# A change to a kernel

A Trainium2 kernel in raw Bass. Each change is traced through the code before it is run; then its result is given, and at the end why.

## The inputs

From the reference program:

~~~python
D_MODEL = 1024
BATCH = 1
SEQ = 256
DEPTH = 1
D_MIX = D_MODEL
EPS = 1e-6
NEG = -1e30
FORCE = 1e6
F_FLOOR = 1e-30
NSA_HEADS = 8
NSA_KV_GROUPS = 2
NSA_HD = 64
CMP_LEN = 32
CMP_STRIDE = 16
CMP_HID = 256
SEL_BLOCK = 64
SEL_TOPK = 16
SEL_QBLOCK = 32
WINDOW = 512
WIN_QBLOCK = 128
HG_HEADS = 4
HG_DK = 128
HG_DV = 128
HG_CHUNK = 64
D_FF = 2752
NSA_WIDTH = NSA_HEADS * NSA_HD
HG_WIDTH = HG_HEADS * HG_DV
KV_W = NSA_KV_GROUPS * NSA_HD
IN_SIZES = (NSA_WIDTH, KV_W, KV_W, KV_W, KV_W, KV_W, KV_W, NSA_HEADS * 3,
            HG_HEADS * HG_DK, HG_HEADS * HG_DK, HG_WIDTH, HG_WIDTH)
IN_COLS = sum(IN_SIZES)
IN_SPLITS = tuple(int(v) for v in np.cumsum(IN_SIZES)[:-1])
DEPTH_2 = 2
N_A = DEPTH_2 // 2
N_B = DEPTH_2 - N_A
PLE_DIM = 256
FOX_HEADS = 16
FOX_HEAD_DIM = D_MODEL // FOX_HEADS
FOX_IN = 3 * D_MODEL + FOX_HEADS
FOX_GATE_BIAS = 3.0
MLA_HEADS = 16
QK_NOPE_DIM = 128
QK_ROPE_DIM = 64
V_HEAD_DIM = 128
Q_LORA_RANK = 384
KV_LORA_RANK = 256
ROPE_THETA = 10000.0
def setup_inputs(seed=0):
    out = dict(first_inputs(seed))
    for name, value in second_inputs(seed + 1).items():
        if name != "x":
            out[name + "_2"] = value
    return out
def setup_inputs(seed=0):
    import zlib
    import numpy as np
    out = dict(_drawn_inputs(seed))
    spreads = {}
    factors = {'ffn1_norm': 5.764,
     'mix_norm': 4.595,
     'cmp_pos_k': 8.0,
     'cmp_pos_v': 22.148,
     'hgrn_out_norm': 7.341,
     'ffn2_norm': 8.0,
     'final_norm': 2.926,
     'ple_b_gate_2': 8.0,
     'fox_b_f_2': 44.448,
     'mla_q_norm_2': 8.0,
     'kv_norm_2': 8.0}
    for name, (base, spread) in spreads.items():
        noise = np.random.default_rng([zlib.crc32(name.encode()), seed]).standard_normal(out[name].shape)
        drawn = base * np.exp(spread * noise) if base else spread * noise
        out[name] = __import__('jax').numpy.asarray(drawn.astype(out[name].dtype))
    for name, factor in factors.items():
        out[name] = (out[name] * factor).astype(out[name].dtype)
    return out
~~~

## The kernel

This version passes the check below. Parts that the changes do not touch are left out, as marked.

~~~python
from contextlib import ExitStack
import numpy as np
import concourse.bass as bass
from concourse import mybir
F32 = mybir.dt.float32
F32R = mybir.dt.float32r
U32 = mybir.dt.uint32
ALU = mybir.AluOpType
ACTF = mybir.ActivationFunctionType
AX_X = mybir.AxisListType.X
P = 128
SEQ = 256
TB = SEQ // P
D = 1024
KD = D // P
# ... lines 16 to 20 left out
GU = KD * 2 * P
# ... lines 22 to 25 left out
CMP_LEN = 32
STRIDE = 16
NB = SEQ // STRIDE - 1
# ... lines 29 to 42 left out
CHUNK = 3072
RAW_SLOTS = 4
# ... lines 45 to 51 left out
def const_table():
# ... lines 53 to 64 left out
    end = np.arange(NB) * STRIDE + CMP_LEN - 1
    away = tok[:, :, None] - end[None, None, :]
# ... lines 67 to 78 left out
class Line:
# ... lines 80 to 82 left out
    def wait_ge(self, sem, value):
        if value > self.seen.get(id(sem), 0):
            self.engine.wait_ge(sem, value)
            self.seen[id(sem)] = value
class Own:
    def __init__(self, line, sem):
        self.line, self.sem, self.n = line, sem, 0
    def step(self, instruction):
        instruction.then_inc(self.sem, 1)
        self.n += 1
        return self.n
    def wait(self, n):
        self.line.wait_ge(self.sem, n)
class Chunk:
    def __init__(self, name, source, cols, cuts, by_pool, at):
        self.name, self.source, self.cols, self.at = name, source, cols, at
        self.pieces = cuts if name == "mla_up" else list(zip(cuts, cuts[1:]))
        self.by_pool = by_pool
        self.packed = False
        self.apart = name in ("fox_v", "hg_g") and at == 1
        self.slot = self.landed = self.pair = self.before = None
        self.hi_at = self.lo_at = self.pool_at = None
def weight_stream(t):
    def cuts(name, i, cols):
        part = lambda n: tuple(cols * j // n for j in range(n + 1))
        if name.startswith("ffn"):
            if i:
                return (0, GU // 2, GU, FF_COLS)
            if name in ("ffn_c", "ffn_d", "ffn_e", "ffn_f"):
                return (0, GU // 2, GU, FF_COLS)
            return (0, GU // 4, GU // 2, 3 * GU // 4, GU, FF_COLS)
        if name == "nsa_a":
            return (0, GU // 2, GU, cols)
        if name in ("ple0_g1", "ple1_g1") and i == 0:
            return (0, GU // 2, GU, cols)
        if (name == "fox_qk" and i >= 2) or (name == "fox_o1" and i == 0):
            return part(4)
        if name == "mla_up":
            queries = [(4 * P * k, 4 * P * k + 3 * P) for k in range(QL // P)]
            at = 4 * QL
            return queries + [(at, at + 384), (at + 384, at + 768), (at + 768, cols)]
        if name == "mla_o1" and i == 0:
            return part(6)
        return (0, cols // 4 * 2, cols)
# ... lines 127 to 133 stand in the diff
    behind_cmp = {("hg_fq", 2): 0, ("hg_fq", 3): 1, ("hg_v", 0): 2, ("hg_v", 1): 3}
    for name in ("ffn_a", "hg_g", "nsa_v", "hg_fq", "hg_v", "nsa_b", "nsa_c", "w_out1", "w_out2",
                 "ffn_b", "ffn_c", "fox_v", "fox_qk", "fox_o1", "fox_o2", "ffn_d", "ple0_p",
                 "ple0_g1", "ple0_g2", "ffn_e", "kv_down1", "kv_down2", "mla_dq", "mla_up", "mla_o1", "mla_o2",
                 "ffn_f", "ple1_p", "ple1_g1", "ple1_g2"):
        for i in range(t[name].shape[0]):
# ... lines 140 to 145 left out
            take(name, i)
            chunks[-1].packed = name in ("ffn_a", "ffn_b") and i == FF_TILES - 1
    landed = [0] * RAW_SLOTS
    split, paired = [], []
    for i, c in enumerate(chunks):
        c.slot = i % RAW_SLOTS
        landed[c.slot] += 16
        c.landed = landed[c.slot]
        if not c.pieces:
            continue
        split.append(i)
        if c.apart:
            continue
        c.pair = len(paired) % 2
        c.before = paired[-2] if len(paired) >= 2 else None
        paired.append(i)
    order = [(i, j) for i in split for j in range(len(chunks[i].pieces))]
    for name in FFN:
        at = first[name]
# ... lines 165 to 167 left out
    for apart, behind in ((place["hg_g", 1], first["nsa_a"]), (place["fox_v", 1], place["fox_f", 0])):
        at = order.index((behind, 0))
        for piece in range(2):
            order.remove((apart, piece))
            order.insert(at + piece, (apart, piece))
    hi = lo = pool = 0
    for i, c in enumerate(chunks):
        c.hi_at, c.lo_at, c.pool_at = ([0] * len(c.pieces) for _ in range(3))
# ... lines 176 to 182 stand in the diff
        c.hi_at[j], c.lo_at[j], c.pool_at[j] = hi, lo, pool
    return chunks, first, place
HELD = (4, 4, 4, 4, 4, 4)
HELD_AT = 29824
FFN = ("ffn_a", "ffn_b", "ffn_c", "ffn_d", "ffn_e", "ffn_f")
# ... lines 188 to 194 left out
def build(nc, t, out):
    with ExitStack() as ctx:
        def sb(name, shape, dt=F32, on=ctx):
            return on.enter_context(nc.sbuf_tensor(name, shape, dt))
        def sem(name):
# ... lines 200 to 205 stand in the diff
            sem(n) for n in ("gains_landed", "ident_landed", "const_landed", "small_landed"))
        out_gain_landed, cmp_landed, kvq_landed, ple_landed, out_landed = (
            sem(n) for n in ("out_gain_landed", "cmp_landed", "kvq_landed", "ple_landed", "out_landed"))
        cum_out_landed, cum_in_landed = sem("cum_out_landed"), sem("cum_in_landed")
        w_hi_made, w_lo_made, w_lo_pool_made = sem("w_hi_made"), sem("w_lo_made"), sem("w_lo_pool_made")
        out_used = sem("out_used")
        acc_made, added, squared, rooted, normed, turned, xT_hi_made, xT_lo_made, x_scaled = (
# ... lines 213 to 218 stand in the diff
        raw = [sb(f"w_raw{i}", [P, CHUNK]) for i in range(RAW_SLOTS)]
        w_hi = [sb(f"w_hi{i}", [P, CHUNK], F32R) for i in range(2)]
        w_lo = [sb(f"w_lo{i}", [P, CHUNK], F32R) for i in range(2)]
        x = sb("x", [P, TB, D])
        xn = sb("xn", [P, TB, D])
# ... lines 224 to 227 left out
        gains = sb("gains", [P, 2 * D])
        const = sb("const", [P, N_CONST])
        sig = [sb(f"ff_silu{i}", [P, SEQ]) for i in range(2)]
# ... lines 231 to 235 left out
        with ExitStack() as held:
            sb("held_below", [P, HELD_AT // 4], on=held)
            held_hi, held_lo = (sb(f"held_w_{n}", [P, 2, D], F32R, held) for n in ("hi", "lo"))
# ... lines 239 to 244 left out
        rstd = sb("rstd", [P, TB])
        expo = sb("minus_half", [P, 1])
        small = sb("small", [P, 64])
        psum = [ctx.enter_context(nc.psum_tensor(f"bank{i}", [P, 512], F32)) for i in range(8)]
        def cst(name, rows=P):
            a, n = CONST_COLS[name]
            return const[0:rows, a:a + n]
# ... lines 252 to 257 stand in the diff
            return slice(b * P, (b + 1) * P)
        def downs_signalled(f):
            return sum(FF_TILES - n for n in HELD[:f])
        def freed(i, upto):
            c = chunks[i]
            at = c.at
            if c.name in FFN:
                f = FFN.index(c.name)
                if upto <= GU:
# ... lines 267 to 281 left out
        def is_held(c, piece):
            return c.name in FFN and HELD[FFN.index(c.name)] > 2 and c.at >= FF_TILES - 2 and c.pieces[piece][0] >= GU
        def is_ahead(c, piece):
            return c.name in ("ffn_d", "ffn_e", "ffn_f") and c.at == 0 and c.pieces[piece][1] <= GU
# ... lines 286 to 291 left out
        def split_views(c, piece):
            a, b = c.pieces[piece]
            if c.packed and b <= GU:
                units = raw[c.slot][:, a:b].rearrange("p (g u) -> p g u", u=P)[:, :, 0:64]
                return units, [w[c.pair][:, a // 2:b // 2].rearrange("p (g u) -> p g u", u=64) for w in (w_hi, w_lo)]
            if is_held(c, piece):
                return raw[c.slot][:, a:b], [w[:, c.at % 2, :] for w in (held_hi, held_lo)]
            if c.apart:
                return raw[c.slot][:, a:b], [w[:, a:b] for w in apart_views(c)]
            if is_ahead(c, piece):
                return raw[c.slot][:, a:b], [w[:, a:b] for w in ahead_views(c)]
            return raw[c.slot][:, a:b], [w[c.pair][:, a:b] for w in (w_hi, w_lo)]
# ... lines 304 to 310 stand in the diff
                    act.wait_ge(acc_made, 4 * FFN_NORM[f - 1])
                if FFN_INPUT[f] in BY_FIRST_BLOCK:
                    act.wait_ge(gate_up_made, FF_TILES * f + 1)
            elif is_ahead(c, piece) and c.name == "ffn_d":
                act.wait_ge(key_bias_made, FOX_H)
            elif is_ahead(c, piece):
# ... lines 317 to 321 left out
            src, (hi, _) = split_views(c, piece)
            nc.scalar.activation(hi, src, ACTF.Copy).then_inc(w_hi_made, 1)
        def split_lo(i, piece):
            c = chunks[i]
            dve.wait_ge(w_hi_made, c.hi_at[piece])
            src, (hi, lo) = split_views(c, piece)
# ... lines 328 to 334 stand in the diff
                                        ALU.subtract).then_inc(w_lo_pool_made, 1)
        def wait_split(line, i, a=0, b=CHUNK):
# ... lines 337 to 343 stand in the diff
        def feature_major(o, hi, lo, col, k_tiles, a_hi, a_lo, ks):
            last = 3 * k_tiles - 1
            n = 3 * ks[0]
# ... lines 347 to 361 left out
        def token_major(o, hi, lo, col, width, ks, a_hi, a_lo, b, first_k, last_k):
            n = 0
            for j, k in enumerate(ks):
                c = slice(col(j), col(j) + width)
                for a, w in ((a_hi, hi), (a_lo, hi), (a_hi, lo)):
                    ins = nc.tensor.matmul(o, a(k)[:, tok_of(b)], w[:, c], start=(first_k and n == 0),
# ... lines 368 to 373 left out
            return 3 if n in BY_BLOCKS else 2
        def wait_xT(n, ks):
            pe.wait_ge(xT_lo_made, 4 * n + (front_pieces(n) if ks[-1] < 4 else 4))
# ... lines 377 to 382 stand in the diff
                k0, bank = 4 * half, psum[4 + 2 * b + half]
                if n not in BY_BLOCKS:
                    pe_warm((10 if n else 12, 3, 2, 0)[p])
# ... lines 386 to 433 left out
        def block_tokens(n, i, width, o, b, a_hi, a_lo):
# ... lines 435 to 439 left out
            for k in range(KD):
                pe.wait_ge(xT_hi_made, 4 * n + 2 * b + 1 + k // 4)
                c = slice(width * k, width * (k + 1))
                nc.tensor.matmul(o, a_hi[:, k, tok_of(b)], hi[:, c], start=(k == 0), stop=False)
                nc.tensor.matmul(o, a_hi[:, k, tok_of(b)], lo[:, c], start=False, stop=False)
            for k in range(KD):
                pe.wait_ge(xT_lo_made, 4 * n + 2 * b + 1 + k // 4)
                ins = nc.tensor.matmul(o, a_lo[:, k, tok_of(b)], hi[:, width * k:width * (k + 1)], start=False, stop=(k == KD - 1))
            return ins
        def pe_ffn(f, n, src):
            at = first[FFN[f]]
            def first_products(b, j, ks):
# ... lines 452 to 455 left out
                wait_split(pe, at, 0, GU)
                o = ff_banks(f, 0)[j]
                both = o.rearrange("p (two s) -> p two s", two=2)[:, :, tok_of(b)]
                for k in ks:
                    pe.wait_ge(xT_lo_made, 4 * n + 2 * b + 1 + k // 4)
                    w = slice((2 * k + j) * P, (2 * k + j + 1) * P)
                    if k:
                        nc.tensor.matmul(o[:, tok_of(b)], lo[:, w], xT[:, k, 0, tok_of(b)], start=False, stop=False)
                    ins = nc.tensor.matmul(both, hi[:, w], xT[:, k, :, tok_of(b)], start=(k == 0), stop=(k == KD - 1))
# ... lines 465 to 467 left out
            def gate_up(i):
# ... lines 469 to 490 left out
                wait_split(pe, c, 0, GU)
# ... lines 492 to 502 left out
            def down(i, b, halves=(0, 1)):
                c, s = at + i, hT_of(f, i)
                wait_split(pe, c, GU, FF_COLS)
# ... lines 506 to 570 left out
        def act_squares(n, src, mean, blocks=range(TB)):
            for b in blocks:
                for half in range(2):
                    if n == 0:
                        act.wait_ge(x_landed[b], 16)
# ... lines 576 to 589 left out
        def turned_views(n, p):
            b, half = piece_of(n, p)
            k0, bank = 4 * half, psum[4 + 2 * b + half]
            return [z[:, k0:k0 + 4, tok_of(b)] for z in ((o2_hi, o2_lo) if n == 8 else (xT_hi, xT_lo))] + [bank[:, :].rearrange("p (k t) -> p k t", t=P)]
        def act_turn(n, pieces=range(4)):
            for p in pieces:
                hi, _, got = turned_views(n, p)
                act.wait_ge(turned, 4 * n + p + 1)
                nc.scalar.activation(hi, got, ACTF.Copy).then_inc(xT_hi_made, 1)
# ... lines 599 to 601 left out
        def behind_ffn(f):
# ... lines 603 to 605 left out
            if FFN[f] == "ffn_a":
                return [], [(i, piece) for i in (nxt, nxt + 2) for piece in range(2)]
            late = {"ffn_d": 1, "ffn_f": 1}.get(FFN[f], 2)
            return [(nxt, 0), (nxt, 1)], [(nxt + 1, j) for j in range(late)]
        def act_ffn(f, aside=lambda: None, later=lambda: None):
            at, n0 = first[FFN[f]], FF_TILES * f
            def activate(i):
# ... lines 613 to 615 left out
                if by_two_sums(f, i):
                    act.wait_ge(gate_summed, summed_tiles(f, i))
                    gate = sig[s][:, :]
# ... lines 619 to 622 left out
                nc.scalar.activation(sig[s][r, :], gate[r, :], ACTF.Silu).then_inc(silu_made, 1)
# ... lines 624 to 629 left out
                nc.scalar.activation(hT_hi[z][r, :], sig[s][r, :], ACTF.Copy).then_inc(h_hi_made, 1)
# ... lines 631 to 643 left out
            if FFN[f] == "ffn_b":
                activate(FF_TILES - 1)
                for i, piece in early:
                    split_hi(i, piece)
                return
            for i, piece in early:
                split_hi(i, piece)
            activate(FF_TILES - 1)
            for i, piece in late:
                split_hi(i, piece)
        def act_split(i, a=0, b=None):
            for piece in range(a, len(chunks[i].pieces) if b is None else b):
                split_hi(i, piece)
        def dve_mean(n, b, eps):
            dve.wait_ge(squared, 2 * n + b + 1)
            m = dve_own.step(nc.vector.tensor_scalar(rstd[:, b:b + 1], square_sums[:, b, 0:1], 1.0 / D, eps, ALU.mult, ALU.add))
            dve_own.wait(m)
            nc.vector.scalar_tensor_tensor(rstd[:, b:b + 1], square_sums[:, b, 1:2], 1.0 / D, rstd[:, b:b + 1],
                                           ALU.mult, ALU.add).then_inc(var_made, 1)
        def dve_add(n, b, scale):
            for half in range(2):
                xs = x[:, b, half_of(half)]
# ... lines 666 to 670 left out
        def dve_minus_mean(n, b):
            dve.wait_ge(added, 4 * (n - 1) + 2 * b + 2)
            m = dve_own.step(nc.vector.tensor_scalar(minus_mean[:, b:b + 1], row_sums[:, b, 0:1], -1.0 / D, None, ALU.mult))
            dve_own.wait(m)
# ... lines 675 to 683 stand in the diff
            dve.wait_ge(xT_hi_made, 4 * n + p + 1)
            nc.vector.tensor_tensor(lo, got, hi.bitcast(F32), ALU.subtract).then_inc(xT_lo_made, 1)
        def dve_turn_first(apply):
            dve_mean(0, 0, RMS_EPS)
# ... lines 688 to 700 stand in the diff
                b, half = piece_of(n, p)
                if p < 2:
                    dve_mean(n, b, eps)
                apply(n, b, half_of(half))
                if p >= 1:
                    dve_low(n, p - 1)
            dve_low(n, 3)
        def dve_norm_blocks(n, add, root=lambda: None, second=lambda: None, between=lambda: None):
            centred = {}
            for b in range(TB):
                add(b)
                dve.wait_ge(gains_landed, 16 * (n + 1))
                dve.wait_ge(mean_made, 2 * (n - 4) + b + 1)
                for half in range(2):
                    c = half_of(half)
                    centred[half] = dve_own.step(nc.vector.scalar_tensor_tensor(
                        xn[:, b, c], x[:, b, c], minus_mean[:, b:b + 1], gains[:, c], ALU.add, ALU.mult))
# ... lines 718 to 720 left out
                for half in range(2):
                    c = half_of(half)
                    dve_own.wait(centred[half])
                    nc.vector.scalar_tensor_tensor(x[:, b, c], xn[:, b, c], rstd[:, b:b + 1], gains[:, D + c.start:D + c.stop],
# ... lines 725 to 727 left out
        def dve_rms_blocks(n, apply, squares, second):
            for b in range(TB):
# ... lines 730 to 737 left out
                for half in range(2):
                    apply(n, b, half_of(half))
            dve_lows(n, 1)
        def dve_lows(n, b):
            dve_low(n, 2 * b)
            dve_low(n, 2 * b + 1)
        def dve_ffn(f, aside=lambda: None, later=lambda: None):
            at, n0 = first[FFN[f]], FF_TILES * f
            def activate(i):
                s, z = i % 2, hT_of(f, i)
                gate, up = ff_banks(f, i)
                if by_two_sums(f, i):
                    dve.wait_ge(gate_up_made, n0 + i + 1)
                    nc.vector.tensor_reduce(sig[s][:, :], gate.rearrange("p (two s) -> p s two", two=2), AX_X, ALU.add).then_inc(gate_summed, 1)
# ... lines 752 to 757 left out
                nc.vector.tensor_tensor(sig[s][r, :], sig[s][r, :], up, ALU.mult).then_inc(h_made, 1)
                dve.wait_ge(h_hi_made, n0 + i + 1)
                nc.vector.tensor_tensor(hT_lo[z][r, :], sig[s][r, :], hT_hi[z][r, :].bitcast(F32),
# ... lines 761 to 774 left out
            if FFN[f] == "ffn_b":
# ... lines 776 to 778 left out
            for i, piece in early:
                split_lo(i, piece)
# ... lines 781 to 783 left out
        def dve_split(i, a=0, b=None):
            for piece in range(a, len(chunks[i].pieces) if b is None else b):
                split_lo(i, piece)
        def pool_root(n, blocks=range(TB)):
            for b in blocks:
                pool.wait_ge(var_made, 2 * n + b + 1)
                pool.wait_ge(minus_half_made, 1)
                nc.gpsimd.tensor_tensor(rstd[:, b:b + 1], rstd[:, b:b + 1], expo[:, 0:1], ALU.pow).then_inc(rooted, 1)
        var_made = sem("var_made")
        mix_tile, nsa_copied, hv_copied, gate_sig_made, gate_made_hg = (
            sem(n) for n in ("mix_tile", "nsa_copied", "hv_copied", "gate_sig_made", "hg_gate_made"))
        lb_diff_made, lb_exp_made, fk_sig_made, q_sig_made, q_made, floor_made, logs_made = (
            sem(n) for n in ("lb_diff_made", "lb_exp_made", "fk_sig_made", "q_sig_made", "q_made", "floor_made", "logs_made"))
        gates_sig_made, gates_made = sem("gates_sig_made"), sem("gates_made")
        pads_zeroed, blocks_made, hid_tile, part_made, hid_summed, gelu_made, cmp_made, cmp_copied = (
            sem(n) for n in ("pads_zeroed", "blocks_made", "hid_tile", "part_made", "hid_summed", "gelu_made", "cmp_made",
                             "cmp_copied"))
        left_second_made, gate_scaled = sem("left_second_made"), sem("hg_gate_scaled")
        away_made, decays_made, left_made, right_made, gram_made, cross_made, cross_copied, masked_made = (
            sem(n) for n in ("away_made", "decays_made", "left_made", "right_made", "gram_made", "cross_made", "cross_copied",
                             "masked_made"))
        hg_out_made, o_kept, ms_made, ms_rooted, gated_made, hg_out_turned, hg_hi_made, hg_lo_made = (
            sem(n) for n in ("hg_out_made", "o_kept", "ms_made", "ms_rooted", "gated_made", "hg_out_turned", "hg_hi_made",
                             "hg_lo_made"))
        scored, biased, max_made, soft_made, p_made, p_turned, pT_made, valued, nsa_hi_made, nsa_lo_made = (
            sem(n) for n in ("scored", "biased", "max_made", "soft_made", "p_made", "p_turned", "pT_made", "valued",
                             "nsa_hi_made", "nsa_lo_made"))
        pool_own = Own(pool, sem("pool_own"))
        wgt_made, p_scaled = sem("wgt_made"), sem("p_scaled")
# ... lines 813 to 849 left out
        aT_cross = sig[1][:, 0:P]
        LEVELS = 8
        gains_lent = gains[:, 0:LEVELS * SEQ]
        decayed = [a.rearrange("p (l s) -> p l s", l=LEVELS) for a in (
            gains_lent, logs[:, :, :, :].rearrange("p a h s -> p (a h s)"),
            raw[chunks[first["w_out1"]].slot][:, 0:LEVELS * SEQ], gains_lent)]
# ... lines 856 to 865 left out
        def pe_mixer():
# ... lines 867 to 878 left out
            def compressed(n):
                kv, half = n // 2, n % 2
                c = chunks[place["cmp_w1", n]]
                pe.wait_ge(pads_zeroed, 1)
                pe.wait_ge(nsa_copied, 2)
                pe.wait_ge(blocks_made, 4 * kv + 4)
                pe.wait_ge(w_landed[c.slot], c.landed)
                for j in range(LP // 2):
                    lp = half * LP // 2 + j
                    rows = slice(32 * (lp % 4), 32 * (lp % 4) + N_CMP)
                    ins = nc.tensor.matmul(psum[1][rows, kv * CMP_HID:(kv + 1) * CMP_HID], blocks[:, kv, lp, :],
                                           raw[c.slot][:, j * CMP_HID:(j + 1) * CMP_HID], start=(lp < 4), stop=(lp >= LP - 4))
                ins.then_inc(hid_tile, 1)
# ... lines 892 to 919 left out
            def scores(k):
                qt, rows, _ = nsa_rows(k)
# ... lines 922 to 932 left out
            def values(h):
                g, p = h // 4, pT[h % 2]
                _, _, rows = nsa_rows(h)
# ... lines 936 to 943 left out
            def level_products(u):
                h, b = units[u]
                m = decayed[h]
                t = tok_of(b)
# ... lines 948 to 1024 left out
        def act_mixer():
# ... lines 1026 to 1108 left out
            def value_hi(h):
                _, _, rows = nsa_rows(h)
                act.wait_ge(valued, h + 1)
                nc.scalar.activation(oT_hi[rows, h // 2, :], psum[6][rows, 0:SEQ], ACTF.Copy).then_inc(nsa_hi_made, 1)
            def output_hi(u):
                h, b = units[u]
                act.wait_ge(hg_out_turned, u + 1)
                nc.scalar.activation(oT_hi[:, KD - HG + h, tok_of(b)], psum[6][:, 0:P], ACTF.Copy).then_inc(hg_hi_made, 1)
            def copy_cross(u):
                h, _ = units[u]
# ... lines 1119 to 1175 left out
        def dve_mixer():
            dve_split(first["nsa_a"])
            for n, (half, b, at) in enumerate(gate_tiles):
                dst = hg[:, b, half * SEQ:(half + 1) * SEQ]
                dve.wait_ge(gate_sig_made, n + 1)
                nc.vector.tensor_tensor(dst, dst, psum[at][:, 0:SEQ], ALU.mult).then_inc(gate_made_hg, 1)
# ... lines 1182 to 1221 left out
            def away_levels(h, levels):
# ... lines 1223 to 1228 left out
                for l in levels:
                    v, dst = runs(b, l), runs(m[:, l, :], l)
                    n = SEQ >> (l + 1)
                    end = v[:, :, 0, (1 << l) - 1:1 << l].to_broadcast([P, n, 1 << l])
# ... lines 1233 to 1247 left out
            def right(h):
# ... lines 1249 to 1251 left out
                for l in range(8):
                    dst, src = runs(m[:, l, :], l)[:, :, 1, :], runs(v, l)[:, :, 1, :]
                    ins = nc.vector.tensor_tensor(dst, dst, src, ALU.mult)
                ins.then_inc(right_made, 1)
            def left(h):
                m, v = decayed[h], hk[:, h, :]
                dve.wait_ge(decays_made, h + 1)
                for l in range(8):
                    dst, src = runs(m[:, l, :], l)[:, :, 0, :], runs(v, l)[:, :, 0, :]
# ... lines 1261 to 1303 left out
            def value_lo(h):
                _, _, rows = nsa_rows(h)
# ... lines 1306 to 1373 left out
        def pool_mixer():
            pool.wait_ge(mix_tile, 4)
            nc.gpsimd.memset(blocks[:, :, :, GROUPS * NB:N_CMP], 0.0).then_inc(pads_zeroed, 1)
            def left(h):
                m, v = decayed[h], hk[:, h, :]
                pool.wait_ge(decays_made, h + 1)
                for l in range(8):
                    dst, src = runs(m[:, l, :], l)[:, :, 0, :], runs(v, l)[:, :, 0, :]
# ... lines 1382 to 1389 left out
        att_scored, att_biased, att_max, att_soft, att_p, att_turned, att_pT, att_valued, att_hi, att_lo = (
            sem(n) for n in ("att_scored", "att_biased", "att_max", "att_soft", "att_p", "att_turned", "att_pT", "att_valued",
# ... lines 1392 to 1420 left out
        def act_value_hi(dst, o, a):
            act.wait_ge(att_valued, a + 1)
            nc.scalar.activation(dst, o, ACTF.Copy).then_inc(att_hi, 1)
# ... lines 1424 to 1441 left out
        fox_tile, fox_f_made, fox_v_made, fox_qk_made = (sem(n) for n in ("fox_tile", "fox_f_made", "fox_v_made", "fox_qk_made"))
        ones_made, log_made, cum_made, neg_made, cum_turned, q_cum_made, key_bias_made = (
            sem(n) for n in ("ones_made", "log_made", "cum_made", "neg_made", "cum_turned", "q_cum_made", "key_bias_made"))
# ... lines 1445 to 1541 left out
        def act_fox():
# ... lines 1543 to 1562 left out
            def copy_projected(p, part):
                dst, scale = ((fox_q, 64 ** -0.5), (fox_k, 1.0))[part]
# ... lines 1565 to 1567 left out
                nc.scalar.activation(dst[p % 2][:, :], psum[part][:, 0:SEQ], ACTF.Copy, scale=scale).then_inc(fox_qk_made, 1)
# ... lines 1569 to 1644 left out
        mla_tile, mla_copied, rope_made, k_rope_made = (sem(n) for n in ("mla_tile", "mla_copied", "rope_made", "k_rope_made"))
        lat_squared, lat_mean, lat_rooted, lat_made, lat_turned, lat_hi, lat_lo = (
            sem(n) for n in ("lat_squared", "lat_mean", "lat_rooted", "lat_made", "lat_turned", "lat_hi", "lat_lo"))
# ... lines 1648 to 1698 left out
        def pe_mla():
# ... lines 1700 to 1702 left out
            def turn_latent(j):
                n, _, _, _, bank = lat_views(j)
# ... lines 1705 to 1793 left out
        def act_latents(js):
            for j in js:
                src, dst, _, tile = latents[j]
                act.wait_ge(mla_tile, tile)
                act.wait_ge(normed, 4 * 8 + 4)
                nc.scalar.activation(dst, src, ACTF.Square, accum_out=lat_stat[:, j, 0:1]).then_inc(lat_squared, 1)
        def act_turned_latents(js):
            for j in js:
                _, hi, _, got, _ = lat_views(j)
                act.wait_ge(lat_turned, j + 1)
                nc.scalar.activation(hi, got, ACTF.Copy).then_inc(lat_hi, 1)
        def act_mla():
# ... lines 1806 to 1809 left out
            def copied(dst, src, tile, free):
                act.wait_ge(mla_tile, tile)
                act.wait_ge(*free)
                nc.scalar.activation(dst, src, ACTF.Copy).then_inc(mla_copied, 1)
# ... lines 1814 to 1857 left out
        def dve_latents(js):
# ... lines 1859 to 1862 left out
            for j in js:
                src, dst, gain, _ = latents[j]
                dve.wait_ge(lat_rooted, j + 1)
                dve.wait_ge(kvq_landed, 32)
                nc.vector.scalar_tensor_tensor(dst, src, lat_stat[:, j, 1:2], gain, ALU.mult, ALU.mult).then_inc(lat_made, 1)
        def dve_turned_latents(js):
            for j in js:
                _, hi, lo, got, _ = lat_views(j)
                dve.wait_ge(lat_hi, j + 1)
                nc.vector.tensor_tensor(lo, got, hi.bitcast(F32), ALU.subtract).then_inc(lat_lo, 1)
        def dve_mla():
# ... lines 1874 to 1880 left out
            for rows, with_cos, with_sin in ((low, plain, swapped), (high, swapped, plain)):
                nc.vector.tensor_tensor(k_rope[rows, :], with_cos[rows, :], cos[rows, :], ALU.mult)
                nc.vector.tensor_tensor(sig[0][rows, :], with_sin[rows, :], sin[rows, :], ALU.mult).then_inc(k_rope_made, 1)
            dve.wait_ge(k_rope_made, 2)
            nc.vector.tensor_tensor(k_rope[:, :], k_rope[:, :], sig[0][:, :], ALU.add).then_inc(k_rope_made, 1)
# ... lines 1886 to 1932 left out
        proj_made, proj_kept, pT_hi_made, pT_lo_made, gate_made, gated = (
            sem(n) for n in ("proj_made", "proj_kept", "pT_hi_made", "pT_lo_made", "ple_gate_made", "ple_gated"))
        bias_hi_made, bias_lo_made = sem("ple_bias_hi_made"), sem("ple_bias_lo_made")
# ... lines 1936 to 1985 left out
        def act_ple_keep(layer, b):
            for half in range(2):
                act.wait_ge(proj_made, 4 * layer + 2 * b + half + 1)
                nc.scalar.activation(ple[layer]["proj"][:, b, half_of(half)], psum[PROJECTED[2 * b + half]][:, :],
                                     ACTF.Copy).then_inc(proj_kept, 1)
        def act_ple_gate(layer):
# ... lines 1992 to 1994 left out
            act_turn(n, (0, 1))
# ... lines 1996 to 1999 left out
            act_turn(n, (2, 3))
            act_scale(n)
            act_split(first[f"ple{layer}_g2"])
        def act_ple_sigmoid(layer, b, halves=range(2)):
            for half in halves:
                act.wait_ge(acc_made, 4 * PLE_NORM[layer] + 2 * b + half + 1)
                nc.scalar.activation(ple[layer]["z"][:, b, half_of(half)], psum[2 * b + half][:, :],
                                     ACTF.Sigmoid).then_inc(gate_made, 1)
        def dve_ple_input(layer):
# ... lines 2009 to 2012 left out
            nc.vector.tensor_tensor(e["two_rows"][:, :], ident[:, 0:1].to_broadcast([P, P]), ident[:, 64:65].to_broadcast([P, P]),
# ... lines 2014 to 2030 left out
        def dve_ple_add(layer, n, b, halves=range(2)):
            e = ple[layer]
            for half in halves:
                c = half_of(half)
# ... lines 2035 to 2041 left out
        def sp_program():
            def load(i):
                c = chunks[i]
                left = i - RAW_SLOTS
                if left >= 0:
                    if chunks[left].name == "cmp_w1":
# ... lines 2048 to 2064 stand in the diff
            nc.sync.dma_start(out_gain[:, :], t["gains"][0:1, D:D + P].to_broadcast([P, P])).then_inc(out_gain_landed, 16)
            nc.sync.dma_start(pos[:, :, :], t["cmp_pos"]).then_inc(cmp_landed, 16)
            nc.sync.dma_start(w2[:, :, :, :], t["cmp_w2"]).then_inc(cmp_landed, 16)
            load_gains(1)
            loads(RAW_SLOTS, first["ffn_b"] + 1)
            sp.wait_ge(gram_made, 12)
            sp.wait_ge(cross_made, 3)
            loads(first["ffn_b"] + 1, first["ffn_b"] + 2)
# ... lines 2073 to 2075 left out
            loads(first["ffn_b"] + 2, first["ffn_b"] + RAW_SLOTS)
            load_gains(3)
            loads(first["ffn_b"] + RAW_SLOTS, first["ffn_c"] + RAW_SLOTS)
# ... lines 2079 to 2085 left out
            nc.sync.dma_start(k_cum[:, :], t["cum_scratch"].rearrange("h s -> (h s)").unsqueeze(0).to_broadcast(
# ... lines 2087 to 2092 left out
            nc.sync.dma_start(ple[0]["z"][:, 0, :], t["gains"][14:15, 0:D].to_broadcast([P, D])).then_inc(ple_landed, 16)
# ... lines 2094 to 2097 left out
            nc.sync.dma_start(kvq_gain[:, 0:KL], t["gains"][12:13, 0:KL].to_broadcast([P, KL])).then_inc(kvq_landed, 16)
            nc.sync.dma_start(kvq_gain[:, KL:KL + QL], t["gains"][13:14, 0:QL].to_broadcast([P, QL])).then_inc(kvq_landed, 16)
# ... lines 2100 to 2104 left out
            nc.sync.dma_start(ple[1]["z"][:, 0, :], t["gains"][15:16, 0:D].to_broadcast([P, D])).then_inc(ple_landed, 16)
            loads(first["ffn_f"] + RAW_SLOTS, len(chunks))
            load_gains(11)
            for b, c, pieces in ((0, slice(0, D), 2), (1, half_of(0), 3), (1, half_of(1), 4)):
                sp.wait_ge(normed, 4 * 11 + pieces)
# ... lines 2110 to 2115 stand in the diff
            pe_ffn(1, 2, xn)
            pe_ffn(2, 3, x)
            pe_fox()
# ... lines 2119 to 2122 left out
            pe_shared_kv()
            pe_mla()
            pe_ffn(5, 9, x)
# ... lines 2126 to 2134 stand in the diff
            act_ffn(0, act_lower_bound)
            act_squares(1, x, False, (0,))
            act_turn(1, (0, 1))
            act_split(first["nsa_a"], 0, 1)
            act_squares(1, x, False, (1,))
            act_turn(1, (2, 3))
            act_mixer()
            act_squares(2, x, False)
            act_turn(2)
# ... lines 2144 to 2146 left out
            act_turn(3, (0, 1))
            act_squares(3, x, False, (1,))
            act_turn(3, (2, 3))
            act_ffn(2, lambda: act_scale(3))
            act_squares(4, x, True, (0,))
            act_turn(4, (0, 1))
# ... lines 2153 to 2155 left out
            act_turn(4, (2, 3))
            act_fox()
            act_squares(5, x, True, (0,))
            act_turn(5, (0, 1))
            act_squares(5, x, True, (1,))
            act_turn(5, (2, 3))
# ... lines 2162 to 2167 left out
            act_turn(7, (0, 1))
            act_ple_sigmoid(0, 1, (1,))
            act_squares(7, x, True, (1,))
            act_turn(7, (2, 3))
# ... lines 2172 to 2174 left out
            act_turn(8, (0, 1))
            act_split(first["mla_dq"], 1)
            act_latents((0, 1))
            act_turn(8, (2, 3))
            act_mla()
            act_squares(9, x, True, (0,))
            act_turn(9, (0, 1))
            act_squares(9, x, True, (1,))
            act_turn(9, (2, 3))
# ... lines 2184 to 2188 left out
        def dve_program():
# ... lines 2190 to 2198 left out
            def rest_of(f):
                return lambda: [split_lo(i, piece) for i, piece in behind_ffn(f)[1][1:]]
# ... lines 2201 to 2247 left out
            dve_norm_blocks(9, add_mla)
            dve_lows(9, 1)
            dve_ffn(5, later=lambda: dve_ple_input(1))
# ... lines 2251 to 2258 stand in the diff
            pool_root(3)
            pool_root(4)
            pool_fox()
# ... lines 2262 to 2276 left out
def chunk(*parts):
    return np.concatenate([rows_of(w) for w in parts], 2).reshape(1, P, -1)
def ffn_chunks(w_gu, w_down):
    f = w_down.shape[0]
    pad = FF_TILES * P - f
    wide = lambda w: np.concatenate([w, np.zeros((D, pad), np.float32)], 1)
    gate = rows_of(wide(w_gu[:, :f])).reshape(P, KD, FF_TILES, 1, P)
    up = rows_of(wide(w_gu[:, f:])).reshape(P, KD, FF_TILES, 1, P)
    gu = np.concatenate([gate, up], 3).transpose(2, 0, 1, 3, 4).reshape(FF_TILES, P, GU)
    down = np.concatenate([w_down, np.zeros((pad, D), np.float32)], 0).reshape(FF_TILES, P, D)
    return np.concatenate([gu, down], 2)
def k_chunks(w, per=3):
    r = rows_of(w)
    n = r.shape[1] // per
    whole = r[:, :n * per].reshape(P, n, per * D).transpose(1, 0, 2)
    rest = r[:, n * per:].reshape(1, P, -1)
    return whole, rest
def layouts(a):
    t = {"const": const_table(), "x": a["x"][0]}
    t["ffn_a"] = ffn_chunks(a["ffn1_w_gu"][0], a["ffn1_w_down"][0])
    t["ffn_b"] = ffn_chunks(a["ffn2_w_gu"][0], a["ffn2_w_down"][0])
# ... lines 2298 to 2305 left out
    nq, kc, vc, ks, vs, kw, vw, gl, hq, hf, hi, hg = (w[:, e - s:e] for e, s in zip(ends, sizes))
# ... lines 2307 to 2325 left out
    gains = np.zeros((16, 2 * D), np.float32)
    for i, g in enumerate((a["ffn1_norm"][0], a["mix_norm"][0], a["ffn2_norm"][0], a["final_norm"])):
        gains[i, :D] = g
    gains[0, D:D + P] = a["hgrn_out_norm"][0]
    for i in range(2):
        for j in range(4):
            gains[4 + 4 * i + j, :D] = a["ln_g_2"][i, j]
            gains[4 + 4 * i + j, D:] = a["ln_b_2"][i, j]
        gains[14 + i, :D] = a["ple_b_gate_2"][i]
    gains[12, :KL] = a["kv_norm_2"]
    gains[13, :QL] = a["mla_q_norm_2"][0]
    t["gains"] = gains
    w = a["fox_w_in_2"][0]
    fq, fk, fv, ff = w[:, :D], w[:, D:2 * D], w[:, 2 * D:3 * D], w[:, 3 * D:]
# ... lines 2340 to 2348 left out
    half = ROPE // 2
# ... lines 2350 to 2377 left out
~~~

## The check

Each version is built for the chip and then run in the instruction-level simulator with its race detector on. The run must end, and the outputs must be finite and agree with the reference within bounds. A version can fail by a data race, a semaphore race, a deadlock, NaN or inf, wrong values, a read of memory that it has not written, or a refusal by the build. The simulator fills memory that was never written with NaN and refuses most reads of bytes that still belong to an earlier tile.

## Change 1, to the kernel above

~~~diff
--- before.py
+++ after.py
@@ -127,7 +127,7 @@
     chunks, first, place = [], {}, {}
     def take(name, i):
         n, _, cols = t[name].shape
-        by_pool = 4 if (name, i) == ("ffn_b", 0) else 0
+        by_pool = {("ffn_a", 0): (3,), ("ffn_b", 0): (0, 1, 2, 3)}.get((name, i), ())
         place[name, i] = len(chunks)
         first.setdefault(name, len(chunks))
         chunks.append(Chunk(name, t[name][i, :, :], cols, cuts(name, i, cols) if name != "cmp_w1" else (), by_pool, i))
@@ -176,7 +176,7 @@
     for i, j in order:
         c = chunks[i]
         hi += 1
-        if j < c.by_pool:
+        if j in c.by_pool:
             pool += 1
         else:
             lo += 1
@@ -200,6 +200,7 @@
             return ctx.enter_context(nc.semaphore(name))
         pe, act, dve, pool, sp = (Line(e) for e in (nc.tensor, nc.scalar, nc.vector, nc.gpsimd, nc.sync))
         chunks, first, place = weight_stream(t)
+        w_front_landed = sem("w_front_landed")
         w_landed = [sem(f"w_landed_{i}") for i in range(RAW_SLOTS)]
         x_landed = [sem(f"x_landed_{b}") for b in range(TB)]
         gains_landed, ident_landed, const_landed, small_landed = (
@@ -213,6 +214,7 @@
             sem(n) for n in ("acc_made", "added", "squared", "rooted", "normed", "turned", "xT_hi_made", "xT_lo_made",
                              "x_scaled"))
         minus_half_made, mean_made = sem("minus_half_made"), sem("mean_made")
+        ones_row_made, gains_spread = sem("ones_row_made"), sem("gains_spread")
         gate_up_made, gate_summed, silu_made, h_made, h_hi_made, h_lo_made, down_made = (
             sem(n) for n in ("gate_up_made", "gate_summed", "silu_made", "h_made", "h_hi_made", "h_lo_made", "down_made"))
         act_own, dve_own = Own(act, sem("act_own")), Own(dve, sem("dve_own"))
@@ -252,6 +254,7 @@
         def bcast(ap, axis, shape):
             return ap.unsqueeze(axis).to_broadcast(shape)
         ident = cst("ident")
+        ones_row = sig[1][0:1, 0:P]
         def half_of(h):
             return slice(512 * h, 512 * (h + 1))
         def tok_of(b):
@@ -304,7 +307,10 @@
         def split_hi(i, piece):
             c = chunks[i]
             a, b = c.pieces[piece]
-            act.wait_ge(w_landed[c.slot], c.landed)
+            if i == 0 and b <= GU // 2:
+                act.wait_ge(w_front_landed, 16)
+            else:
+                act.wait_ge(w_landed[c.slot], c.landed)
             if is_held(c, piece):
                 f = FFN.index(c.name)
                 if f:
@@ -328,7 +334,7 @@
             nc.vector.tensor_tensor(lo, src, hi.bitcast(F32), ALU.subtract).then_inc(w_lo_made, 1)
         def split_lo_pool(i):
             c = chunks[i]
-            for piece in range(c.by_pool):
+            for piece in c.by_pool:
                 a, b = c.pieces[piece]
                 pool.wait_ge(w_hi_made, c.hi_at[piece])
                 nc.gpsimd.tensor_tensor(w_lo[c.pair][:, a:b], raw[c.slot][:, a:b], w_hi[c.pair][:, a:b].bitcast(F32),
@@ -337,7 +343,7 @@
             c = chunks[i]
             for j, (p, q) in enumerate(c.pieces):
                 if p < b and q > a:
-                    if j < c.by_pool:
+                    if j in c.by_pool:
                         line.wait_ge(w_lo_pool_made, c.pool_at[j])
                     else:
                         line.wait_ge(w_lo_made, c.lo_at[j])
@@ -377,6 +383,12 @@
         def pe_warm(count):
             for _ in range(count):
                 nc.tensor.matmul(psum[7][:, 0:P], ident, ident, start=True, stop=True)
+        def pe_spread_gains():
+            pe.wait_ge(ones_row_made, 1)
+            pe.wait_ge(gains_landed, 16)
+            for half in range(2):
+                ins = nc.tensor.matmul(psum[half][:, :], ones_row, gains[0:1, half_of(half)], start=True, stop=True)
+            ins.then_inc(gains_spread, 1)
         def pe_turn(n, src, pieces=range(4)):
             for p in pieces:
                 b, half = piece_of(n, p)
@@ -675,9 +687,14 @@
             nc.vector.scalar_tensor_tensor(minus_mean[:, b:b + 1], row_sums[:, b, 1:2], -1.0 / D, minus_mean[:, b:b + 1],
                                            ALU.mult, ALU.add).then_inc(mean_made, 1)
         def dve_rms_apply(n, b, c, dst):
-            dve.wait_ge(gains_landed, 16 * (n + 1))
+            gain = gains[:, c]
+            if n == 0:
+                dve.wait_ge(gains_spread, 1)
+                gain = psum[c.start // 512][:, :]
+            else:
+                dve.wait_ge(gains_landed, 16 * (n + 1))
             dve.wait_ge(rooted, 2 * n + b + 1)
-            nc.vector.scalar_tensor_tensor(dst[:, b, c], x[:, b, c], rstd[:, b:b + 1], gains[:, c],
+            nc.vector.scalar_tensor_tensor(dst[:, b, c], x[:, b, c], rstd[:, b:b + 1], gain,
                                            ALU.mult, ALU.mult).then_inc(normed, 1)
         def dve_low(n, p):
             hi, lo, got = turned_views(n, p)
@@ -688,13 +705,13 @@
             apply(0, 0, half_of(0))
             dve_mean(0, 1, RMS_EPS)
             apply(0, 1, half_of(0))
-            dve_low(0, 0)
             apply(0, 0, half_of(1))
-            dve_low(0, 1)
             apply(0, 1, half_of(1))
             dve_split(first["ffn_a"], 0, 2)
+            dve_low(0, 0)
+            dve_low(0, 1)
+            dve_split(first["ffn_a"], 2, 3)
             dve_low(0, 2)
-            dve_split(first["ffn_a"], 2, 4)
             dve_low(0, 3)
         def dve_turn(n, apply, eps):
             for p in range(4):
@@ -2048,17 +2065,20 @@
                         sp.wait_ge(hid_tile, chunks[left].at + 1)
                     else:
                         wait_split(sp, left)
-                nc.sync.dma_start(raw[c.slot][:, 0:c.cols], c.source).then_inc(w_landed[c.slot], 16)
+                at = 0
+                if i == 0:
+                    at = GU // 2
+                    nc.sync.dma_start(raw[c.slot][:, 0:at], c.source[:, 0:at]).then_inc(w_front_landed, 16)
+                nc.sync.dma_start(raw[c.slot][:, at:c.cols], c.source[:, at:c.cols]).then_inc(w_landed[c.slot], 16)
             def loads(a, b):
                 for i in range(a, b):
                     load(i)
             def load_gains(n):
                 sp.wait_ge(normed, 4 * n)
                 nc.sync.dma_start(gains[:, 0:2 * D], t["gains"][n:n + 1, :].to_broadcast([P, 2 * D])).then_inc(gains_landed, 16)
+            nc.sync.dma_start(x[:, 0, :], t["x"][tok_of(0), :]).then_inc(x_landed[0], 16)
             nc.sync.dma_start(const[:, 0:P], t["const"][:, 0:P]).then_inc(ident_landed, 16)
-            for b in range(TB):
-                nc.sync.dma_start(x[:, b, :], t["x"][tok_of(b), :]).then_inc(x_landed[b], 16)
-            nc.sync.dma_start(gains[:, 0:D], t["gains"][0:1, 0:D].to_broadcast([P, D])).then_inc(gains_landed, 16)
+            nc.sync.dma_start(gains[0:1, 0:D], t["gains"][0:1, 0:D]).then_inc(gains_landed, 16)
             loads(0, RAW_SLOTS)
             nc.sync.dma_start(const[:, P:N_CONST], t["const"][:, P:N_CONST]).then_inc(const_landed, 16)
             nc.sync.dma_start(small[:, 0:HG + 2], t["small"]).then_inc(small_landed, 16)
@@ -2110,6 +2130,7 @@
                 nc.sync.dma_start(out[tok_of(b), c], x[:, b, c]).then_inc(out_landed, 16)
             sp.wait_ge(out_landed, 3 * 16)
         def pe_program():
+            pe_spread_gains()
             pe.wait_ge(ident_landed, 16)
             pe_ffn(0, 0, xn)
             pe_mixer()
@@ -2126,9 +2147,12 @@
             pe_ple_project(1)
             pe_ple_gate(1)
         def act_program():
+            nc.scalar.dma_start(x[:, 1, :], t["x"][tok_of(1), :]).then_inc(x_landed[1], 16)
             act_squares(0, x, False)
-            act_turn(0, (0, 1))
-            act_split(first["ffn_a"], 0, 2)
+            act_turn(0, (0,))
+            act_split(first["ffn_a"], 0, 1)
+            act_turn(0, (1,))
+            act_split(first["ffn_a"], 1, 2)
             act_turn(0, (2,))
             act_split(first["ffn_a"], 2, 4)
             act_turn(0, (3,))
@@ -2251,8 +2275,10 @@
             dve_ple_gate(1)
             dve_norm_blocks(11, lambda b: add_gated(1, 11, b))
         def pool_program():
+            nc.gpsimd.memset(ones_row, 1.0).then_inc(ones_row_made, 1)
             nc.gpsimd.memset(expo[:, :], -0.5).then_inc(minus_half_made, 1)
             pool_root(0)
+            split_lo_pool(first["ffn_a"])
             pool_root(1)
             pool_mixer()
             pool_root(2)
~~~

### Trace

1. Hunks in order.
 - `take`: `by_pool` becomes a tuple, (3,) for `("ffn_a", 0)` and (0,1,2,3) for `("ffn_b", 0)`.
 - Count loop, `split_lo_pool` and `wait_split` test or iterate that tuple. These touch `w_lo_made`, `w_lo_pool_made`, `w_lo`.
 - New semaphores: `w_front_landed`, `ones_row_made`, `gains_spread`.
 - `ones_row` is a view of `sig[1]`, partition 0, 128 columns.
 - `split_hi`: pieces of chunk 0 up to `GU // 2` wait on `w_front_landed`.
 - `pe_spread_gains`: two matmuls into `psum[0]` and `psum[1]`.
 - `dve_rms_apply`: for n = 0 the gain comes from those banks.
 - `dve_turn_first`: the four applies come first; `dve_split` is (0,2) and (2,3).
 - `load`: chunk 0 arrives in two DMAs. x block 1 moves to the ACT queue. Only row 0 of gain 0 is loaded.
 - PE, ACT and Pool programs gain the matching calls; the ACT turns and splits are interleaved.

2. Pool share. GU = 8·2·128 = 2048 and FF_COLS = 3072, so chunk 0 of `ffn_a` has pieces 0:512, 512:1024, 1024:1536, 1536:2048, 2048:3072. Piece 3 is in the tuple. In the count loop piece 0 gives lo 1, piece 1 lo 2, piece 2 lo 3, piece 3 pool 1. DVE runs `dve_split(first["ffn_a"], 0, 2)` and `(2, 3)`, three increments, so the counts match execution. Pool runs `split_lo_pool(first["ffn_a"])` straight after `pool_root(0)`, so its increment is number 1, and the four `ffn_b` pieces become 2 to 5. Is piece 3 made twice, or by nobody? The old `(2, 4)` range is cut to `(2, 3)`, so exactly once.

3. Does the Pool write hit live bytes? It writes `w_lo[0][:, 1536:2048]` through the plain view. Chunk 0 is not packed, since packing needs `i == FF_TILES - 1`, and it is the first of its pair, so `c.before` is None. It waits `pool.wait_ge(w_hi_made, c.hi_at[piece])`. PE waits through `if j in c.by_pool: line.wait_ge(w_lo_pool_made, c.pool_at[j])`, and SP's slot reuse takes the same `wait_split`. Whether a hidden line still treats `by_pool` as a number cannot be read; the three printed uses are all converted.

4. Chunk 0 in two DMAs. The front writes raw[0] 0:1024 with `w_front_landed` += 16; the rest writes 1024:3072 with `w_landed[0]` += 16, which equals `c.landed`. Could a piece straddle the cut? Pieces 0 and 1 end at 512 and 1024 and wait on the front; piece 2 starts at 1024 and waits on the other. None straddles. Each DMA has its own semaphore, so the hazard the Trainium skill describes, two DMAs in flight filling one count, does not arise. DVE and Pool read raw only behind `w_hi_made`. Chunk 4 reuses slot 0 after `wait_split(sp, left)`, which covers every piece of chunk 0 and so both DMAs.

5. x block 1 on ACT. `nc.scalar.dma_start(x[:, 1, :], ...)` raises `x_landed[1]`. In `act_squares`, `act.wait_ge(x_landed[b], 16)` guards the read. DVE reads x[:, 1] after `rooted` 2, behind `var_made`, `squared` and that wait. Closed.

6. `pe_spread_gains`. Operands: `ones_row` is [1,128] fp32 and `gains[0:1, half]` is [1,512] fp32. The product is [128,512], exactly one bank each, with start=True. K = 1 at partition 0 is legal, and 1.0 times the gain is the gain. Writers before the read: the Pool memset raises `ones_row_made`, and the row DMA raises `gains_landed` to 16; PE waits for both. Do other rows of `gains` get read unwritten? For n = 0 DVE no longer reads `gains`; `load_gains(1)` fills all rows before n = 1 waits for 32, and that DMA follows `sp.wait_ge(normed, 4 * n)` with n = 1, which lies after `gains_spread` and so after PE's read and the first increment.

7. Is `sig[1]` overwritten before PE reads it? Its users in FFN 0 follow `gate_up_made`, raised by PE matmuls behind xT, behind `normed`, behind `gains_spread`. Ordered. An act_squares scrap there is excluded by size: squares run over half rows of 512 and `sig` is 256 wide. The actual scrap destination is in left-out lines.

8. New DVE read: `scalar_tensor_tensor` with x in SBUF, the `rstd` pointer in SBUF and the gain in PSUM. The Trainium skill allows one PSUM tensor input on VectorE and does not count pointer scalars, so this is legal. `c.start // 512` gives bank 0 for half 0 and bank 1 for half 1, matching the loop in the spread. `gains_spread` sits on the second matmul; the skill states that matmuls complete in program order, so both banks are ready.

9. Can PE overwrite or collide in banks 0 and 1 while DVE still reads gains? Turns write `psum[4 + 2 * b + half]`, 4 to 7, and `pe_warm` writes bank 7. The accumulators are printed as `psum[2*b+half]`, 0 to 3. The banks from `ff_banks` are hidden; suppose they include 0 or 1. Gate/up goes through `wait_split`, needing at least `w_lo_made` from DVE. In the new order all four `apply` calls precede the first `dve_split` and `dve_low`; with VectorE strict FIFO, those increments come after the last gain read. That reorder closes it for either bank choice. Without it `dve_low(0, 1)` would have come before the last apply.

10. Deadlock walk. SP loads x0, ident, gain row, weights without waits. ACT: squares for both blocks. DVE: mean 0, apply (0,h0), mean 1, then applies to `normed` 4; Pool supplies `rooted` 1 and 2 with no wait on weights. PE turns piece 0; ACT turns 0, splits 0, turns 1, splits 1. DVE then has `w_hi_made` 2, splits 0 and 1, then lows 0 and 1 need `xT_hi_made` 1 and 2, already given. ACT turns 2, splits 2 and 3: DVE split 2, Pool split 3. ACT turns 3; DVE lows 2, 3. Could PE wait for lows 0 and 1 before turning piece 2? These need only ACT's turns 0 and 1 and splits 0 and 1, so still no cycle. PE waiting for all of GU before turn 2 would already have hung against the old ACT order, where turn 2 preceded split 2. `xT_hi_made` stays in order 0,1,2,3, and `w_hi_made` in pieces 0,1,2,3.

11. Is Pool kept from later work? Its new wait needs only `w_hi_made` 4, then `pool_root(1)` follows. `pool.wait_ge(minus_half_made, 1)` is kept. Three more semaphores join a visible count of around 150, under the 256 on the core, of which some are reserved.

12. Weighing. No printed line shows a fault. The riskiest new access is DVE's read of gains in banks 0 and 1 against PE's later writes; the four applies standing before `dve_split(first["ffn_a"], 0, 2)` close it. What remains is hidden: scrap targets of the squares and unseen uses of `by_pool`. The forecast is that the version passes.

Verdict before the run: it passes the check (chance of passing: 83 in 100).

### Result

The version passed the check. It also gave the right result on a Trainium2 chip.

## Why change 1 passed

A near version failed with a semaphore race:

~~~text
SemaphoreRace: Activation (I-11134) waits for semaphore $100 w_landed_0 >= 16, which can be met by SP (I-52) (incremented it to 16) and also by SP (I-53) (incremented it to 32): on hardware the wait may pass after either.
~~~

From that version to this one:

~~~diff
--- before.py
+++ after.py
@@ -150,9 +150,6 @@
     for i, c in enumerate(chunks):
         c.slot = i % RAW_SLOTS
-        c.parts = ((0, GU // 2), (GU // 2, c.cols)) if i == 0 else ((0, c.cols),)
-        c.landed = []
-        for _ in c.parts:
-            landed[c.slot] += 16
-            c.landed.append(landed[c.slot])
+        landed[c.slot] += 16
+        c.landed = landed[c.slot]
         if not c.pieces:
             continue
@@ -204,4 +201,5 @@
         pe, act, dve, pool, sp = (Line(e) for e in (nc.tensor, nc.scalar, nc.vector, nc.gpsimd, nc.sync))
         chunks, first, place = weight_stream(t)
+        w_front_landed = sem("w_front_landed")
         w_landed = [sem(f"w_landed_{i}") for i in range(RAW_SLOTS)]
         x_landed = [sem(f"x_landed_{b}") for b in range(TB)]
@@ -310,5 +308,8 @@
             c = chunks[i]
             a, b = c.pieces[piece]
-            act.wait_ge(w_landed[c.slot], next(at for (_, end), at in zip(c.parts, c.landed) if b <= end))
+            if i == 0 and b <= GU // 2:
+                act.wait_ge(w_front_landed, 16)
+            else:
+                act.wait_ge(w_landed[c.slot], c.landed)
             if is_held(c, piece):
                 f = FFN.index(c.name)
@@ -899,5 +900,5 @@
                 pe.wait_ge(nsa_copied, 2)
                 pe.wait_ge(blocks_made, 4 * kv + 4)
-                pe.wait_ge(w_landed[c.slot], c.landed[-1])
+                pe.wait_ge(w_landed[c.slot], c.landed)
                 for j in range(LP // 2):
                     lp = half * LP // 2 + j
@@ -2065,6 +2066,9 @@
                     else:
                         wait_split(sp, left)
-                for a, b in c.parts:
-                    nc.sync.dma_start(raw[c.slot][:, a:b], c.source[:, a:b]).then_inc(w_landed[c.slot], 16)
+                at = 0
+                if i == 0:
+                    at = GU // 2
+                    nc.sync.dma_start(raw[c.slot][:, 0:at], c.source[:, 0:at]).then_inc(w_front_landed, 16)
+                nc.sync.dma_start(raw[c.slot][:, at:c.cols], c.source[:, at:c.cols]).then_inc(w_landed[c.slot], 16)
             def loads(a, b):
                 for i in range(a, b):
~~~

The riskiest spot is chunk 0 arriving in two DMAs that are in flight together on SP's queue. ACT must read columns 0 to 1023 while the second transfer may still be moving. The passing version gives the front its own semaphore: `.then_inc(w_front_landed, 16)`, and pieces 0 and 1 (ends 512 and 1024) wait `act.wait_ge(w_front_landed, 16)`. Only one DMA raises that semaphore. Pieces 2 to 4 wait for `w_landed[0]` at `c.landed`, 16. The next increment of that semaphore belongs to chunk 4, whose load stands behind `wait_split(sp, left)` on chunk 0.

The near version put both parts on one semaphore, with `c.landed` at 16 and 32. The message names that pair: the wait `w_landed_0 >= 16` can be met by SP I-52 and also by I-53.

The rule comes from the message and agrees with the Trainium skill on DMA. A DMA's 16 counts come from engines that finish independently, so two DMAs in flight on one semaphore can reach 16 before the first has landed. An early pass would let ACT split weights that are not there yet; that harm on a chip is not run.

The gains in banks 0 and 1 are a second risk. All four `apply` calls precede `dve_split(first["ffn_a"], 0, 2)`, so DVE has issued its last gain read before the low parts that PE's weight waits need.

The trace in hindsight. Step 4 decided it: "Each DMA has its own semaphore" is the property the near version lacks. The piece cuts, the lo counts 1 to 3, pool counts 1 and 2 to 5, and the 16 and 32 gain counts recount correctly. Step 11's "visible count of around 150" is high: the printed names come to 138 with the three new ones, still below the 256 on the core, of which some are reserved. Step 9 credits the reorder too much: in the old order too all four applies stood before the first `dve_split`, so the printed `wait_split(pe, c, 0, GU)` already put PE's gate and up products behind the last gain read. Steps 2, 3, 7 and 9 lean on left-out lines: the reordering in the FFN loop, other uses of `by_pool`, the target of the squares and `ff_banks`. For this version the pass settles those doubts in the simulator; the chip run separately gave the right result.

To carry over. When one load is split into two DMAs so that a reader can start on the first part, check that the early wait is on a semaphore no other in-flight DMA raises; a lower threshold on a semaphore shared with such a DMA does not identify the first part.
